# A change to a kernel

A Trainium2 kernel in raw Bass. Each change is traced through the code before it is run; then its result is given, and at the end why.

## The inputs

From the reference program:

~~~python
D_MODEL = 2048
BATCH = 1
SEQ = 256
DEPTH = 1
CHUNK = 64
EPS = 1e-6
M_HEADS = 4
M_DV = 256
M_DQK = 128
M_WIDTH = M_HEADS * M_DV
M_QK_WIDTH = M_HEADS * M_DQK
C_WIDTH = 1024
C_GROUPS = 8
C_KERNEL = 3
D_FF = 5504
F_KERNEL = 3
SPLIT_SIZES = (M_QK_WIDTH, M_QK_WIDTH, M_WIDTH, M_WIDTH, M_HEADS, M_HEADS,
               C_WIDTH, C_WIDTH, C_WIDTH, D_MODEL, D_MODEL)
IN_WIDTH = sum(SPLIT_SIZES)
F_GATE_OFFSET = 2 * M_QK_WIDTH + 2 * M_WIDTH + M_HEADS
N_META = 16
POOL_WIDTH = D_MODEL
POOL_WINDOWS = (2, 4, 8, 16)
POOL_GROUPS = len(POOL_WINDOWS)
POOL_GROUP_DIM = POOL_WIDTH // POOL_GROUPS
LRU_WIDTH = D_MODEL
LRU_HEAD_DIM = 256
LRU_HEADS = LRU_WIDTH // LRU_HEAD_DIM
CONV_WIDTH = 4
LRU_C = 8.0
D_FF_2 = 4 * D_MODEL
NORM_EPS = 1e-6
IN_SPLITS = (POOL_WIDTH,
             POOL_WIDTH + LRU_WIDTH,
             POOL_WIDTH + 2 * LRU_WIDTH,
             POOL_WIDTH + 2 * LRU_WIDTH + D_MODEL)
IN_COLS = POOL_WIDTH + 2 * LRU_WIDTH + 2 * D_MODEL
def setup_inputs(seed=0):
    out = dict(first_inputs(seed))
    for name, value in second_inputs(seed + 1).items():
        if name != "x":
            out[name + "_2"] = value
    return out
def setup_inputs(seed=0):
    import zlib
    import numpy as np
    out = dict(_drawn_inputs(seed))
    spreads = {}
    factors = {'mlstm_head_g': 8.0,
     'norm_ffn_g': 3.693,
     'ffn_conv_b': 3.738,
     'norm1_g_2': 5.058,
     'pool_scale_2': 18.8,
     'conv_b_2': 12.913,
     'gate_a_b_2': 200.0,
     'gate_x_b_2': 200.0,
     'norm2_g_2': 14.487,
     'final_g_2': 22.031}
    for name, (base, spread) in spreads.items():
        noise = np.random.default_rng([zlib.crc32(name.encode()), seed]).standard_normal(out[name].shape)
        drawn = base * np.exp(spread * noise) if base else spread * noise
        out[name] = __import__('jax').numpy.asarray(drawn.astype(out[name].dtype))
    for name, factor in factors.items():
        out[name] = (out[name] * factor).astype(out[name].dtype)
    return out
~~~

## The kernel

This version passes the check below. Parts that the changes do not touch are left out, as marked.

~~~python
import concourse.bass as bass
from concourse import mybir
from contextlib import ExitStack
F32 = mybir.dt.float32
F32R = mybir.dt.float32r
ALU = mybir.AluOpType
ACT = mybir.ActivationFunctionType
AX = mybir.AxisListType
ds = bass.ds
P = 128
D = 2048
T = 256
NT = D // P
META = 16
TM = META + T
GW = 4
CK = 4
NC = GW * P
HALF = CK // 2 * NC
RAW = 4
SLOTS = 4
AHEAD = 3
HEADS, DQK, DV = 4, 128, 256
GATE_COL = 3072
FF_TILES = 43
FF2_TILES = 64
LRU_TILES = NT
EPS = 1e-6
NEG = -1e30
class Phase:
    def __init__(self, name, groups, chunks, unroll=False):
        self.name, self.groups, self.chunks, self.unroll = name, groups, chunks, unroll
        self.bodies = groups // 2
# ... lines 34 to 47 left out
        ph = Phase(name, groups, chunks, name in unrolled)
        ph.g0, ph.c0 = g, c
# ... lines 50 to 54 left out
STAGES = [
# ... lines 56 to 62 left out
COLUMN = {}
# ... lines 64 to 68 left out
def build(nc, a, out):
    PH, GROUPS, CHUNKS = plan()
    ctx = ExitStack()
    with ctx:
        def sb(name, shape, dt=F32, stack=ctx):
            return stack.enter_context(nc.sbuf_tensor(name, shape, dt))
        sems = {}
        def sem(name):
            if name not in sems:
                sems[name] = ctx.enter_context(nc.semaphore(name))
            return sems[name]
# ... lines 80 to 93 left out
        work = sb("work", [P, 8752])
# ... lines 95 to 97 left out
        psum = ctx.enter_context(nc.psum_tensor("psum", [P, 8, 512], F32))
        def view(t, at, *shape):
            n = 1
            for s in shape:
                n *= s
            v = t[:, at:at + n]
            if len(shape) == 2:
                v = v.rearrange("p (a b) -> p a b", b=shape[1])
            return v
        def col(name, i=0):
            return cols[:, COLUMN[name][0] + i:COLUMN[name][0] + i + 1]
        def dcol(name, i):
            return cols[:, ds(COLUMN[name][0] + i, 1)]
        ysum = view(work, 4112, GW, T)
# ... lines 112 to 114 left out
        my = view(misc, 0, GW, T)
        ms = view(misc, 1024, GW, T)
# ... lines 117 to 145 left out
        lam = [sb(f"lam_{j}", [P, NT]) for j in range(4)]
        mask = work[:, 8336:8336 + T]
        onecol = sb("onecol", [P, HEADS, HEADS])
        chunk_loaded = [sem(f"chunk_loaded_{r}") for r in range(RAW)]
        hi_ready, lo_ready, half_used = sem("hi_ready"), sem("lo_ready"), sem("half_used")
        low_copied, psum_freed = sem("low_copied"), sem("psum_freed")
        C_GATES = PH["lru_gates"].c0
        NO_LOW = ("lru_in", "pool_in", "lru_gates")
        n = 0
        for ph in PH.values():
            ph.lc0 = n
            if ph.name not in NO_LOW:
                n += ph.groups
        def loaded_value(c4, gates):
            return 16 * (c4 + 1) + (16 if gates else 0)
        def by_tiles(w):
            return w.rearrange("(k p) n -> p k n", p=P)
# ... lines 163 to 170 left out
        SOURCE = {
# ... lines 172 to 180 left out
        UP_FIRST = {"up_0": 0, "up_1": 16, "up_2": 32, "up_3": 40}
        block = ctx.enter_context(nc.Block())
        def HB(ph):
            return int(4 * ph.chunks)
        def chunk_value(ph, i, loc):
            if isinstance(i, int):
                half = 2 * ph.c0 + HB(ph) * i + loc
                return 16 * (half // 2 // RAW + 1) + (16 if half // 2 >= C_GATES else 0)
            first = ph.c0 // RAW + (HB(ph) // 2 // RAW) * i
            return 16 * (first + loc // 2 // RAW + 1) + (16 if ph.c0 >= C_GATES else 0)
        def last_of_all(ph, i, loc):
            return 2 * ph.c0 + HB(ph) * i + loc >= 2 * CHUNKS
        final_phase = PH["mlp2_3"]
        def half_number(ph, i, loc):
            return 2 * ph.c0 + HB(ph) * i + loc if isinstance(i, int) else loc
        def loop(eng, ph, body):
            if ph.unroll or ph is final_phase:
                for i in range(ph.bodies):
                    body(i)
            else:
                with eng.Fori(0, ph.bodies) as i:
                    body(i)
        STAGE_DMAS = sum(len(r) for r in STAGES)
        @block.sync
        def _(sp):
            sp.dma_start(x_nat, a["x"][0].rearrange("(t p) n -> p t n", p=P)).then_inc(sem("x_loaded"), 16)
            def load(c, c_slot, dst_cols, src):
                if not (isinstance(c, int) and c < RAW):
                    sp.wait_ge(lo_ready, 2 * c - 2 * RAW + 2)
                kt, n = src.shape[1], src.shape[2]
                dst = raw[:, c_slot % RAW, :].rearrange("p (k n) -> p k n", n=dst_cols)[:, 0:kt, 0:n]
                sp.dma_start(dst, src).then_inc(chunk_loaded[c_slot % RAW], 16)
            def load_group(ph, body, i, s):
                nch = ph.chunks
                per_body = 2 * nch
                if ph.name.startswith("up"):
                    tiles = 3 if ph.name == "up_3" else GW
                    first = UP_FIRST[ph.name] * P + s * FF_TILES * P
                    w, k0, c_first = W_up, 0, first
                    column, n = c_first + i * NC, tiles * P
                else:
                    w, k0, c_first = SOURCE[ph.name]
                    column, n = c_first + (2 * i + s) * NC, NC
                for j in range(nch):
                    kt = min(CK, w.shape[1] - k0 - CK * j)
                    cl = s * nch + j
                    load(ph.c0 + per_body * i + cl, cl + (body * per_body if ph.unroll else 0), NC,
                         w[:, k0 + CK * j:k0 + CK * j + kt, ds(column, n)])
            for ph in PH.values():
                if ph.name == "lru_gates":
                    for q in range(4):
                        sp.wait_ge(lo_ready, 2 * (ph.c0 + q) - 2 * RAW + 2)
                        for s, w in enumerate((W_ga, W_gx)):
                            sp.dma_start(raw[:, q, s * HALF:(s + 1) * HALF].rearrange("p (k n) -> p k n", n=256),
                                         w[:, 4 * q:4 * q + 4, :]).then_inc(chunk_loaded[q], 16)
                elif ph.name == "pool_mix":
                    for g in range(4):
                        load(ph.c0 + g, g, NC, W_pool[g])
                elif ph.unroll or ph.name == "qkvo":
                    for i in range(ph.bodies):
                        for s in range(2):
                            load_group(ph, i, i, s)
                else:
                    with sp.Fori(0, ph.bodies) as i:
                        for s in range(2):
                            load_group(ph, 0, i, s)
            for t in range(2):
                sp.wait_ge(sem("out_copied"), 4 * t + 4)
                sp.dma_start(out[0, t * P:(t + 1) * P, :], out_nat[:, t, :]).then_inc(sem("out_stored"), 16)
            sp.wait_ge(sem("out_stored"), 32)
        @block.gpsimd
        def _(pool):
            pool.memset(ident[:, :], 0.0).then_inc(sem("const_cleared"), 1)
            pool.memset(mask, 0.0).then_inc(sem("const_cleared"), 1)
            pool.memset(onecol[:, :, :], 0.0).then_inc(sem("const_cleared"), 1)
            pool.memset(ones[:, :], 1.0).then_inc(sem("ones_ready"), 1)
            pool.memset(eps[:, :], EPS).then_inc(sem("ones_ready"), 1)
            pool.wait_ge(sem("const_cleared"), 3)
            pool.affine_select(out=ident[:, :], in_=ident[:, :], compare_op=ALU.not_equal, fill=1.0,
                               base=0, pattern=[[-1, P]], channel_multiplier=1).then_inc(sem("consts_ready"), 1)
            pool.affine_select(out=mask, in_=mask, compare_op=ALU.is_ge, fill=NEG,
                               base=0, pattern=[[1, T]], channel_multiplier=-1).then_inc(sem("consts_ready"), 1)
            pool.affine_select(out=onecol[:, :, :], in_=onecol[:, :, :], compare_op=ALU.not_equal, fill=1.0,
                               base=0, pattern=[[1, HEADS], [-1, HEADS]], channel_multiplier=0).then_inc(sem("consts_ready"), 1)
        @block.tensor
        def _(pe):
            mm = nc.tensor.matmul
            def spread_row(hd):
                return ident[0:HEADS, hd:hd + 1].to_broadcast([HEADS, P])
            pe.wait_ge(sem("consts_ready"), 3)
            pe.wait_ge(sem("stage_loaded"), STAGE_DMAS * 16)
            for s, rows in enumerate(STAGES):
                nr = sum(n for _, n in rows)
                last = nc.tensor.transpose(psum[:, 4 + s // 4, (s % 4) * P:(s % 4) * P + nr],
# ... lines 275 to 291 left out
            def norm_total(n):
                pe.wait_ge(sem("squares_summed"), 4 * n + 4)
                for q in range(4):
                    last = mm(psum[:, 0, 0:T], ones[:, 0:P], part[:, q, :], start=(q == 0), stop=(q == 3))
                last.then_inc(sem("norm_total"), 1)
            def group(ph, i, s, body, rhs, kts, tiles=GW, waits=()):
                g = ph.g0 + 2 * i + s
                pe.wait_ge(psum_freed, g + 1)
                nh = int(2 * ph.chunks)
                for k in range(nh):
                    if k % 2 == 0 and k // 2 < len(waits):
                        pe.wait_ge(*waits[k // 2])
                    hl = s * nh + k + (body * 2 * nh)
                    pe.wait_ge(lo_ready, 2 * ph.c0 + (2 * nh) * i + s * nh + k + 1)
                    hi = whi[:, hl % SLOTS, :].rearrange("p (k n) -> p k n", n=NC)
                    lo = wlo[:, hl % SLOTS, :].rearrange("p (k n) -> p k n", n=NC)
# ... lines 308 to 343 left out
            def run(name, rhs, kts=NT, tiles=(GW, GW), waits=()):
                ph = PH[name]
                if ph.unroll:
                    for i in range(ph.bodies):
                        for s in range(2):
                            group(ph, i, s, i, rhs, kts, tiles[s], waits)
                else:
                    with pe.Fori(0, ph.bodies) as i:
                        for s in range(2):
                            group(ph, i, s, 0, rhs, kts, tiles[s], waits)
            def from_hn(kt):
                return hn[:, kt, META:META + 2 * T]
            def norm_waits(n):
                return [(sem("norm_split"), 4 * n + q + 1) for q in range(4)]
# ... lines 358 to 384 left out
            def score(hd):
                if hd == 0:
                    pe.wait_ge(sem("z_made"), 1)
                if hd >= 2:
                    pe.wait_ge(sem("st_made"), hd - 1)
                o = psum[:, 6 + hd % 2, :]
                mm(o[:, 0:T], qkvo[:, 4 + hd, 0:P], qkvo[:, hd, :], start=True, stop=True)
                mm(o[:, T:T + P], qkvo[:, 4 + hd, P:T], qkvo[:, hd, P:T], start=True, stop=True)\
                    .then_inc(sem("scores_made"), 1)
            def squares_of(hd):
                pe.wait_ge(sem("num_squared"), hd + 1)
                for v in range(2):
                    last = mm(psum[0:HEADS, 5, 0:T], onecol[:, hd, :], num_sq[hd % 2][:, v, :],
                              start=(hd == 0 and v == 0), stop=(hd == HEADS - 1 and v == 1))
                last.then_inc(sem("squares_used"), 1)
# ... lines 400 to 425 left out
            run("mix_gate", from_hn)
            run("branch_m", lambda kt: act[:, kt, :], kts=8, waits=[(sem("hm_split"), 1), (sem("hm_split"), 2)])
            run("branch_c", lambda kt: act[:, 8 + kt, :], kts=8, waits=[(sem("conv_split"), 1), (sem("conv_split"), 2)])
            run("out1", from_hn, waits=[(sem("merged_split"), q + 1) for q in range(4)])
            norm_total(1)
            from_act = lambda kt: act[:, kt, :]
            run("up_0", from_hn, waits=norm_waits(1))
            run("down_0", from_act, waits=[(sem("ff_split"), q + 1) for q in range(4)])
            run("up_1", from_hn)
            run("down_1", from_act, waits=[(sem("ff_split"), q + 5) for q in range(4)])
            run("up_2", from_hn)
            run("up_3", from_hn, tiles=(3, 3))
            run("down_2", from_act, kts=11, waits=[(sem("ff_split"), q + 9) for q in range(3)])
            norm_total(2)
            norm_total(3)
            for q in range(4):
                pe.wait_ge(sem("norm_split"), 4 * 2 + q + 1)
            pe.wait_ge(sem("lo2_made"), 5)
            for name in ("lru_in", "pool_in"):
# ... lines 445 to 454 left out
            for q in range(4):
                pe.wait_ge(sem("xc_split"), q + 1)
                xq = xc_parts[q % 2]
                for s in range(2):
                    g = ph.g0 + 2 * q + s
                    pe.wait_ge(psum_freed, g + 1)
                    H = 2 * ph.c0 + 2 * q + s
# ... lines 462 to 464 left out
                    for m in range(GW):
                        o = psum[:, 4 * s + m, 0:TM]
                        w = slice(m % 2 * P, (m % 2 + 1) * P)
                        for k in range(2):
# ... lines 469 to 471 left out
                            last = mm(o, lo[:, m // 2, k, w], xq[:, kt, 0:TM], start=False, stop=(k == 1))
                    last.then_inc(half_used, 1)
            run("gelu", from_hn)
            ph = PH["pool_mix"]
            for i in range(2):
                for s in range(2):
                    g4 = 2 * i + s
                    group(ph, i, s, i, lambda kt: act[:, 4 * g4 + kt, :], 4, waits=[(sem("pool_split"), g4 + 1)])
            run("pool_gate", from_hn)
            run("lru_gate", from_hn)
            run("out2", from_act, waits=[(sem("merged2_split"), q + 1) for q in range(4)])
            norm_total(4)
            for q in range(4):
                run(f"mlp1_{q}", from_hn, waits=norm_waits(3) if q == 0 else ())
                run(f"mlp2_{q}", from_act, waits=[(sem("mlp_split"), 4 * q + j + 1) for j in range(4)])
            norm_total(5)
            for t in range(2):
                for q in range(4):
                    pe.wait_ge(sem("final_made"), q + 1)
                    for f in range(4):
                        last = nc.tensor.transpose(psum[:, 4 * t + q, f * P:(f + 1) * P],
# ... lines 493 to 495 left out
        def _(ac):
            A = nc.scalar.activation
            def rows(src, r):
                return src.rearrange("(r p) -> r p", p=P)[0:r, :]
# ... lines 500 to 522 left out
                .then_inc(sem("gate_b_loaded"), 16)
            def split(ph, i, loc):
                hc = 2 * ph.c0 + HB(ph) * i + loc
                n = half_number(ph, i, loc)
                ac.wait_ge(chunk_loaded[n // 2 % RAW], chunk_value(ph, i, loc))
                if not (isinstance(hc, int) and hc < SLOTS):
                    ac.wait_ge(half_used, hc - SLOTS + 1)
                A(whi[:, n % SLOTS, :], raw[:, n // 2 % RAW, n % 2 * HALF:(n % 2 + 1) * HALF], ACT.Copy)\
                    .then_inc(hi_ready, 1)
            def splits(ph, i, s):
                n = HB(ph) // 2
                for k in range(n):
                    loc = AHEAD + s * n + k
                    if not isinstance(i, int) or not last_of_all(ph, i, loc):
                        split(ph, i, loc)
            def low(ph, i, s, bias=None, tiles=GW):
                ac.wait_ge(half_used, HB(ph) * i + 2 * ph.c0 + (s + 1) * (HB(ph) // 2))
                ac.wait_ge(psum_freed, ph.g0 + 2 * i + s + 2)
                if bias is None:
                    A(lowc[:, 0:tiles, :], psum[:, 4 * s:4 * s + tiles, T:2 * T], ACT.Copy).then_inc(low_copied, 1)
                else:
                    for m in range(tiles):
                        last = A(lowc[:, m, :], psum[:, 4 * s + m, T:2 * T], ACT.Identity,
                                 bias=dcol(bias[0], bias[1] + GW * (2 * i + s) + m))
                    last.then_inc(low_copied, 1)
            def run(name, bias=None, tiles=GW, after=None, wide=False):
                ph = PH[name]
                def body(i):
                    for s in range(2):
                        splits(ph, i, s)
                        if not wide:
                            low(ph, i, s, bias, tiles)
                        if after:
                            after(ph, i, s)
                loop(ac, ph, body)
            def square(n, q):
                if n or q:
                    ac.wait_ge(sem("squares_summed"), 4 * n + q)
                A(squares, h[:, 4 * q:4 * q + 4, :], ACT.Square).then_inc(sem("squared"), 1)
            def norm(n, split_at=None):
                ac.wait_ge(sem("norm_total"), n + 1)
                A(rstd[:, :], psum[:, 0, 0:T], ACT.Sqrt, bias=eps[:, 0:1], scale=1.0 / D).then_inc(sem("norm_root"), 1)
                if split_at is not None:
                    for q in range(4):
                        ac.wait_ge(sem("norm_made"), 4 * split_at + q + 1)
                        A(hn[:, 4 * q:4 * q + 4, META:META + T], normed[q % 2], ACT.Copy).then_inc(sem("norm_hi"), 1)
# ... lines 569 to 627 left out
            def mix_sigmoid(ph, i, s):
                ac.wait_ge(psum_freed, ph.g0 + 2 * i + s + 3)
                t = mix_gate[:, ds(GW * (2 * i + s), GW), :]
                A(t, t, ACT.Sigmoid).then_inc(sem("mix_gate_ready"), 1)
            run("mix_gate", bias=("b_in_b", 24), after=mix_sigmoid)
            run("branch_m")
            def merged_high(ph, i, s):
                g = 2 * i + s
                ac.wait_ge(sem("merged"), g + 1)
                A(hn[:, ds(GW * g, GW), META:META + T], mix_gate[:, ds(GW * g, GW), :], ACT.Copy)\
                    .then_inc(sem("merged_hi"), 1)
            run("branch_c", after=merged_high)
            def squares_after(base, n):
                def f(ph, i, s):
                    g = 2 * i + s
                    ac.wait_ge(sem("h_added"), base + g + 1)
                    ac.wait_ge(sem("squares_summed"), 4 * n + g)
                    A(squares, h[:, ds(GW * g, GW), :], ACT.Square).then_inc(sem("squared"), 1)
                return f
            run("out1", after=squares_after(0, 1))
            norm(1, 1)
            def up_after(first, base, tiles=GW):
                def f(ph, i, s):
                    b = base + i
                    ac.wait_ge(psum_freed, ph.g0 + 2 * i + s + 3)
                    for m in range(tiles):
                        t = s * FF_TILES + first + GW * i + m
                        last = A(up_conv[s][:, m, :], up_pad[s][:, m, 2:2 + T], ACT.Identity,
                                 bias=dcol("ffn_conv_b", t), scale=dcol("ffn_w2", t))
                    last.then_inc(sem("ff_tap"), 1)
                    if s == 0:
                        ac.wait_ge(sem("ff_conv"), 2 * b + 1)
                        A(ysum[:, 0:tiles, :], up_conv[0][:, 0:tiles, :], ACT.Sigmoid).then_inc(sem("ff_sigmoid"), 1)
                    else:
                        ac.wait_ge(sem("ff_made"), b + 1)
                        A(act[:, ds(first % 16 + GW * i, tiles), 0:T], normed[0][:, 0:tiles, :], ACT.Copy)\
                            .then_inc(sem("ff_hi"), 1)
# ... lines 665 to 678 left out
            for f in range(NT):
                if f == 0:
                    ac.wait_ge(psum_freed, PH["pool_in"].g0 + 2)
                A(xc[:, f, :], lru_pad[:, f, 3:3 + TM], ACT.Identity,
                  bias=col("conv_b_2", f), scale=col("conv_w_2", 3 * NT + f)).then_inc(sem("lru_tap"), 1)
            def xc_high(q):
                ac.wait_ge(sem("xc_made"), 4 * q + 4)
                if q >= 2:
                    ac.wait_ge(half_used, 2 * PH["lru_gates"].c0 + 2 * (q - 2) + 2)
                A(xc_parts[q % 2][:, :, 0:TM], xc[:, 4 * q:4 * q + 4, :], ACT.Copy).then_inc(sem("xc_hi"), 1)
            xc_high(0)
            xc_high(1)
            run("pool_in", wide=True)
            ph = PH["lru_gates"]
            for q in range(4):
                for s in range(2):
                    splits(ph, q, s)
                for s, (dst, bias) in enumerate(((z_q, "gate_a_b_2"), (i_q, "gate_x_b_2"))):
                    ac.wait_ge(half_used, 2 * ph.c0 + 2 * q + s + 1)
                    if q:
                        ac.wait_ge(sem("lru_scanned"), q)
                    for m in range(GW):
                        last = A(dst[:, m, :], psum[:, 4 * s + m, 0:TM], ACT.Sigmoid, bias=col(bias, 4 * q + m))
                    last.then_inc(sem("gate_sigmoid"), 1)
                ac.wait_ge(sem("log_a_made"), q + 1)
# ... lines 704 to 712 left out
            def gelu(ph, i, s):
                g = 2 * i + s
                ac.wait_ge(psum_freed, ph.g0 + g + 3)
                A(ms, my, ACT.Square).then_inc(sem("gelu_square"), 1)
                ac.wait_ge(sem("gelu_inner"), 2 * g + 2)
                A(ms, ms, ACT.Sigmoid, scale=1.5957691216057308).then_inc(sem("gelu_sigmoid"), 1)
            run("gelu", after=gelu)
            run("pool_mix")
            def gate_sig(name):
                def f(ph, i, s):
                    ac.wait_ge(psum_freed, ph.g0 + 2 * i + s + 3)
                    A(ms, my, ACT.Sigmoid).then_inc(sem(name), 1)
                return f
            def lru_after(ph, i, s):
                g = 2 * i + s
                gate_sig("lru_gate_sigmoid")(ph, i, s)
                ac.wait_ge(sem("merged2"), g + 1)
                A(act[:, ds(GW * g, GW), 0:T], pool_v[:, ds(GW * g, GW), META:TM], ACT.Copy).then_inc(sem("merged2_hi"), 1)
# ... lines 731 to 733 left out
            norm(4, 3)
            def mlp_high(base):
                def f(ph, i, s):
                    g = 2 * i + s
                    ac.wait_ge(sem("mlp_made"), base + g + 1)
                    A(act[:, ds(GW * g, GW), 0:T], normed[0], ACT.Copy).then_inc(sem("mlp_hi"), 1)
                return f
# ... lines 741 to 745 left out
                for q in range(4):
                    ac.wait_ge(sem("out_turned"), 4 * t + q + 1)
                    A(out_nat[:, t, q * 512:(q + 1) * 512], psum[:, 4 * t + q, :], ACT.Copy).then_inc(sem("out_copied"), 1)
        @block.vector
        def _(ve):
            V = nc.vector
            chain = [0]
            def link(ins):
                chain[0] += 1
                ins.then_inc(sem("vector_chain"), 1)
                ve.wait_ge(sem("vector_chain"), chain[0])
            def split(ph, i, loc):
                n = half_number(ph, i, loc)
                ve.wait_ge(hi_ready, 2 * ph.c0 + HB(ph) * i + loc + 1)
                V.tensor_tensor(wlo[:, n % SLOTS, :], raw[:, n // 2 % RAW, n % 2 * HALF:(n % 2 + 1) * HALF],
                                whi[:, n % SLOTS, :].bitcast(F32), ALU.subtract).then_inc(lo_ready, 1)
            def splits(ph, i, s):
                n = HB(ph) // 2
                for k in range(n):
                    loc = AHEAD + s * n + k
                    if not isinstance(i, int) or not last_of_all(ph, i, loc):
                        split(ph, i, loc)
            def total(ph, i, s, dst, tiles=GW, unused=None):
                if unused is not None:
                    ve.wait_ge(*unused)
                ve.wait_ge(low_copied, ph.lc0 + 2 * i + s + 1)
                V.tensor_tensor(dst, psum[:, 4 * s:4 * s + tiles, 0:T], lowc[:, 0:tiles, :], ALU.add)\
                    .then_inc(psum_freed, 1)
            def totalled(ph, i, s):
                ve.wait_ge(psum_freed, ph.g0 + 2 * i + s + 3)
            def run(name, evac):
                ph = PH[name]
                def body(i):
                    for s in range(2):
                        splits(ph, i, s)
                        evac(ph, i, s)
                loop(ve, ph, body)
            def reduce_quarter(n, g):
                ve.wait_ge(sem("squared"), 4 * n + g + 1)
                V.tensor_reduce(part[:, ds(g, 1), :].rearrange("p o t -> p (o t)"), squares.rearrange("p k t -> p t k"),
                                AX.X, ALU.add).then_inc(sem("squares_summed"), 1)
            def low_of(dst, src, high, done):
                V.tensor_tensor(dst, src, high.bitcast(F32), ALU.subtract).then_inc(done, 1)
            H_ADDED = {1: 4, 2: 16, 4: 20, 5: 36}
            def norm(n, g_name, split_at=None, in_place=None, wide=False):
                ve.wait_ge(sem("norm_root"), n + 1)
                if n in H_ADDED:
                    ve.wait_ge(sem("h_added"), H_ADDED[n])
                if n == 0:
                    ve.sem_inc(psum_freed, 1)
                link(V.reciprocal(rstd[:, :], rstd[:, :]))
                if split_at is None:
                    for q in range(4):
                        for m in range(GW):
                            t = h[:, 4 * q + m, :]
                            last = V.scalar_tensor_tensor(t, t, col(g_name, 4 * q + m), rstd[:, :], ALU.mult, ALU.mult)
                        last.then_inc(in_place, 1)
                    return
                def make(q):
                    if q >= 2:
                        ve.wait_ge(sem("norm_split"), 4 * split_at + q - 1)
                        if n == 0:
                            ve.wait_ge(sem("if_used"), q - 1)
                    for m in range(GW):
                        last = V.scalar_tensor_tensor(normed[q % 2][:, m, :], h[:, 4 * q + m, :],
                                                      col(g_name, 4 * q + m), rstd[:, :], ALU.mult, ALU.mult)
                    last.then_inc(sem("norm_made"), 1)
                make(0)
                for q in range(4):
                    if q + 1 < 4:
                        make(q + 1)
                    ve.wait_ge(sem("norm_hi"), 4 * split_at + q + 1)
                    high = hn[:, 4 * q:4 * q + 4, META:META + T]
                    if wide:
                        low_of(lo2[:, 4 * q:4 * q + 4, META:TM], normed[q % 2], high, sem("lo2_made"))
                    low_of(hn[:, 4 * q:4 * q + 4, META + T:META + 2 * T], normed[q % 2], high, sem("norm_split"))
# ... lines 822 to 941 left out
                low_of(act[:, 8 + 4 * q:12 + 4 * q, T:2 * T], conv_in[:, 8 + 4 * q:12 + 4 * q, :],
                       act[:, 8 + 4 * q:12 + 4 * q, 0:T], sem("conv_split"))
            ve.wait_ge(sem("conv_split"), 2)
            run("mix_gate", lambda ph, i, s: total(ph, i, s, mix_gate[:, ds(GW * (2 * i + s), GW), :]))
            def branch_m(ph, i, s):
                g = 2 * i + s
                total(ph, i, s, my, unused=(sem("mixed_m"), g))
                totalled(ph, i, s)
                ve.wait_ge(sem("mix_gate_ready"), 8)
                t = mix_gate[:, ds(GW * g, GW), :]
                V.tensor_tensor(t, t, my, ALU.mult).then_inc(sem("mixed_m"), 1)
            run("branch_m", branch_m)
            def branch_c(ph, i, s):
                g = 2 * i + s
                ve.wait_ge(sem("mixed_m"), 4)
                total(ph, i, s, my, unused=(sem("merged"), g))
                totalled(ph, i, s)
                V.tensor_tensor(ms, mix_gate[:, ds(GW * g + NT, GW), :], my, ALU.mult).then_inc(sem("mixed_c"), 1)
                ve.wait_ge(sem("mixed_c"), g + 1)
                t = mix_gate[:, ds(GW * g, GW), :]
                V.tensor_tensor(t, t, ms, ALU.add).then_inc(sem("merged"), 1)
                ve.wait_ge(sem("merged_hi"), g + 1)
                low_of(hn[:, ds(GW * g, GW), META + T:META + 2 * T], t, hn[:, ds(GW * g, GW), META:META + T],
                       sem("merged_split"))
            run("branch_c", branch_c)
            def residual(base, n=None):
                def f(ph, i, s):
                    g = 2 * i + s
                    total(ph, i, s, ysum, unused=(sem("h_added"), base + g))
                    totalled(ph, i, s)
                    t = h[:, ds(GW * g, GW), :]
                    V.tensor_tensor(t, t, ysum, ALU.add).then_inc(sem("h_added"), 1)
                    if n is not None:
                        reduce_quarter(n, g)
                return f
            run("out1", residual(0, 1))
            norm(1, "norm_ffn_g", split_at=1)
            for s in range(2):
                V.memset(up_pad[s][:, :, 0:2], 0.0).then_inc(sem("up_cleared"), 1)
            ve.wait_ge(sem("up_cleared"), 2)
            def up(first, base, tiles=GW):
                def f(ph, i, s):
                    b = base + i
                    total(ph, i, s, up_pad[s][:, 0:tiles, 2:2 + T], tiles)
                    totalled(ph, i, s)
                    ve.wait_ge(sem("ff_tap"), 2 * b + s + 1)
                    for k in (1, 0):
                        for m in range(tiles):
                            t = s * FF_TILES + first + GW * i + m
                            last = V.scalar_tensor_tensor(up_conv[s][:, m, :], up_pad[s][:, m, k:k + T],
                                                          dcol(f"ffn_w{k}", t), up_conv[s][:, m, :], ALU.mult, ALU.add)
                        if k:
                            last.then_inc(sem("ff_conv_step"), 1)
                            ve.wait_ge(sem("ff_conv_step"), 2 * b + s + 1)
                    last.then_inc(sem("ff_conv"), 1)
                    if s == 0:
                        return
                    ve.wait_ge(sem("ff_conv"), 2 * b + 2)
                    ve.wait_ge(sem("ff_sigmoid"), b + 1)
                    V.tensor_tensor(ysum[:, 0:tiles, :], up_conv[0][:, 0:tiles, :], ysum[:, 0:tiles, :], ALU.mult)\
                        .then_inc(sem("ff_silu"), 1)
                    ve.wait_ge(sem("ff_silu"), b + 1)
                    ve.wait_ge(sem("ff_split"), b)
                    V.tensor_tensor(normed[0][:, 0:tiles, :], ysum[:, 0:tiles, :], up_conv[1][:, 0:tiles, :], ALU.mult)\
                        .then_inc(sem("ff_made"), 1)
                    ve.wait_ge(sem("ff_hi"), b + 1)
                    dst = act[:, ds(first % 16 + GW * i, tiles), :]
                    low_of(dst[:, :, T:2 * T], normed[0][:, 0:tiles, :], dst[:, :, 0:T], sem("ff_split"))
                return f
# ... lines 1011 to 1021 left out
            ve.wait_ge(sem("block_out"), 4)
            norm(3, "norm1_g_2", split_at=2, wide=True)
            V.memset(lru_pad[:, :, 0:3], 0.0).then_inc(sem("lru_cleared"), 1)
            def copy_wide(dst):
                def f(ph, i, s):
                    g = 2 * i + s
                    ve.wait_ge(half_used, 2 * ph.c0 + HB(ph) * i + (s + 1) * (HB(ph) // 2))
                    V.tensor_copy(dst(g), psum[:, 4 * s:4 * s + 4, 0:TM]).then_inc(psum_freed, 1)
                return f
            run("lru_in", copy_wide(lambda g: lru_pad[:, ds(GW * g, GW), 3:3 + TM]))
            totalled(PH["lru_in"], 1, 1)
            ve.wait_ge(sem("lru_cleared"), 1)
            for q in range(4):
# ... lines 1035 to 1044 left out
            def xc_low(q):
                ve.wait_ge(sem("xc_hi"), q + 1)
                x = xc_parts[q % 2]
                low_of(x[:, :, TM:2 * TM], xc[:, 4 * q:4 * q + 4, :], x[:, :, 0:TM], sem("xc_split"))
# ... lines 1049 to 1098 left out
                V.scalar_tensor_tensor(v[:, :, META:TM], src[:, :, META:TM], 1.0 / w, v[:, :, META:TM],
                                       ALU.mult, ALU.subtract).then_inc(sem("pool_diff"), 1)
                ve.wait_ge(sem("pool_hi"), g + 1)
                low_of(act[:, 4 * g:4 * g + 4, T:2 * T], v[:, :, META:TM], act[:, 4 * g:4 * g + 4, 0:T], sem("pool_split"))
            def gelu(ph, i, s):
                g = 2 * i + s
                total(ph, i, s, my, unused=(sem("lru_out"), g))
                totalled(ph, i, s)
                ve.wait_ge(sem("gelu_square"), g + 1)
                V.tensor_scalar(ms, ms, 0.044715, 1.0, ALU.mult, ALU.add).then_inc(sem("gelu_inner"), 1)
                ve.wait_ge(sem("gelu_inner"), 2 * g + 1)
                V.tensor_tensor(ms, ms, my, ALU.mult).then_inc(sem("gelu_inner"), 1)
                ve.wait_ge(sem("gelu_sigmoid"), g + 1)
                V.tensor_tensor(ms, ms, my, ALU.mult).then_inc(sem("gelu_made"), 1)
                ve.wait_ge(sem("gelu_made"), g + 1)
                t = xc[:, ds(GW * g, GW), META:TM]
                V.tensor_tensor(t, t, ms, ALU.mult).then_inc(sem("lru_out"), 1)
            run("gelu", gelu)
            def pool_mix(ph, i, s):
                g = 2 * i + s
                ve.wait_ge(sem("lru_out"), 4)
                total(ph, i, s, my, unused=(sem("pool_out"), g))
                totalled(ph, i, s)
                for m in range(GW):
                    last = V.tensor_scalar(pool_v[:, 4 * g + m, META:TM], my[:, m, :], col("pool_scale_2", 4 * g + m),
                                           None, ALU.mult)
                last.then_inc(sem("pool_out"), 1)
            run("pool_mix", pool_mix)
            def pool_gate(ph, i, s):
                g = 2 * i + s
                total(ph, i, s, my, unused=(sem("pool_out"), 4))
                ve.wait_ge(sem("pool_gate_sigmoid"), g + 1)
                t = pool_v[:, ds(GW * g, GW), META:TM]
                V.tensor_tensor(t, t, ms, ALU.mult).then_inc(sem("pool_gated"), 1)
            run("pool_gate", pool_gate)
            def lru_gate(ph, i, s):
                total(ph, i, s, my)
                g = 2 * i + s
                ve.wait_ge(sem("lru_gate_sigmoid"), g + 1)
                ve.wait_ge(sem("lru_out"), 4)
                V.tensor_tensor(mt, xc[:, ds(GW * g, GW), META:TM], ms, ALU.mult).then_inc(sem("lru_gated"), 1)
                ve.wait_ge(sem("lru_gated"), g + 1)
                ve.wait_ge(sem("pool_gated"), 4)
                t = pool_v[:, ds(GW * g, GW), META:TM]
                V.tensor_tensor(t, t, mt, ALU.add).then_inc(sem("merged2"), 1)
                ve.wait_ge(sem("merged2_hi"), g + 1)
                dst = act[:, ds(GW * g, GW), :]
                low_of(dst[:, :, T:2 * T], t, dst[:, :, 0:T], sem("merged2_split"))
            run("lru_gate", lru_gate)
            run("out2", residual(16, 4))
            norm(4, "norm2_g_2", split_at=3)
            def mlp(base):
                def f(ph, i, s):
                    g = 2 * i + s
                    total(ph, i, s, ysum, unused=(sem("h_added"), 20 + base))
                    totalled(ph, i, s)
                    ve.wait_ge(sem("mlp_split"), base + g)
                    V.scalar_tensor_tensor(normed[0], ysum, 0.0, ysum, ALU.max, ALU.mult).then_inc(sem("mlp_made"), 1)
                    ve.wait_ge(sem("mlp_hi"), base + g + 1)
                    dst = act[:, ds(GW * g, GW), :]
                    low_of(dst[:, :, T:2 * T], normed[0], dst[:, :, 0:T], sem("mlp_split"))
                return f
            for q in range(4):
# ... lines 1162 to 1164 left out
_INS = ["x", "norm_mix_g", "w_in", "b_in", "mlstm_head_g", "w_branch_m", "conv_w", "w_branch_c", "w_out",
# ... lines 1166 to 1169 left out
def kernel(**inputs):
# ... lines 1171 to 1175 left out
    for name in _INS:
        array = np.ascontiguousarray(inputs[name])
        arrays[f"in_{name}"] = array
        args[name] = nc.dram_tensor(f"in_{name}", array.shape, mybir.dt.from_np(array.dtype),
                                    kind="ExternalInput").ap()
    out = nc.dram_tensor("out", (1, T, D), F32, kind="ExternalOutput").ap()
# ... lines 1182 to 1185 left out
~~~

## The check

Each version is built for the chip and then run in the instruction-level simulator with its race detector on. The run must end, and the outputs must be finite and agree with the reference within bounds. A version can fail by a data race, a semaphore race, a deadlock, NaN or inf, wrong values, a read of memory that it has not written, or a refusal by the build. The simulator fills memory that was never written with NaN and refuses most reads of bytes that still belong to an earlier tile. The race detector takes semaphore waits and drains, with what follows from them, as order. Queue order serves between TensorE's matmuls and transposes, except in the row-tile case below; on another engine it does not order a compute instruction's write after an earlier compute instruction's read, whatever the distance. It also counts as data races, when nothing orders them, two engines on one PSUM bank and 32-partition quadrant, reads included; two matmuls from different row tiles of one tiling mode into one bank and quadrant; and two Pool instructions in which different Q7 cores both read or both write the same 16 partitions, the cores being counted from each operand's start partition. A wait on an engine's compute instruction covers its earlier compute instructions. Most reads of SBUF or PSUM bytes last written under another tensor's name are refused, padding included.

## Change 1, to the kernel above

~~~diff
--- before.py
+++ after.py
@@ -149,6 +149,7 @@
         chunk_loaded = [sem(f"chunk_loaded_{r}") for r in range(RAW)]
         hi_ready, lo_ready, half_used = sem("hi_ready"), sem("lo_ready"), sem("half_used")
         low_copied, psum_freed = sem("low_copied"), sem("psum_freed")
+        STARTS_AT_ONE = ("h_added", "mixed_m", "merged", "lru_out", "ff_split", "mlp_split")
         C_GATES = PH["lru_gates"].c0
         NO_LOW = ("lru_in", "pool_in", "lru_gates")
         n = 0
@@ -265,6 +266,7 @@
         @block.tensor
         def _(pe):
             mm = nc.tensor.matmul
+            pe.sem_inc(half_used, 1)
             def spread_row(hd):
                 return ident[0:HEADS, hd:hd + 1].to_broadcast([HEADS, P])
             pe.wait_ge(sem("consts_ready"), 3)
@@ -430,12 +432,12 @@
             norm_total(1)
             from_act = lambda kt: act[:, kt, :]
             run("up_0", from_hn, waits=norm_waits(1))
-            run("down_0", from_act, waits=[(sem("ff_split"), q + 1) for q in range(4)])
+            run("down_0", from_act, waits=[(sem("ff_split"), 1 + q + 1) for q in range(4)])
             run("up_1", from_hn)
-            run("down_1", from_act, waits=[(sem("ff_split"), q + 5) for q in range(4)])
+            run("down_1", from_act, waits=[(sem("ff_split"), 1 + q + 5) for q in range(4)])
             run("up_2", from_hn)
             run("up_3", from_hn, tiles=(3, 3))
-            run("down_2", from_act, kts=11, waits=[(sem("ff_split"), q + 9) for q in range(3)])
+            run("down_2", from_act, kts=11, waits=[(sem("ff_split"), 1 + q + 9) for q in range(3)])
             norm_total(2)
             norm_total(3)
             for q in range(4):
@@ -483,7 +485,7 @@
             norm_total(4)
             for q in range(4):
                 run(f"mlp1_{q}", from_hn, waits=norm_waits(3) if q == 0 else ())
-                run(f"mlp2_{q}", from_act, waits=[(sem("mlp_split"), 4 * q + j + 1) for j in range(4)])
+                run(f"mlp2_{q}", from_act, waits=[(sem("mlp_split"), 1 + 4 * q + j + 1) for j in range(4)])
             norm_total(5)
             for t in range(2):
                 for q in range(4):
@@ -526,7 +528,7 @@
                 n = half_number(ph, i, loc)
                 ac.wait_ge(chunk_loaded[n // 2 % RAW], chunk_value(ph, i, loc))
                 if not (isinstance(hc, int) and hc < SLOTS):
-                    ac.wait_ge(half_used, hc - SLOTS + 1)
+                    ac.wait_ge(half_used, 1 + hc - SLOTS + 1)
                 A(whi[:, n % SLOTS, :], raw[:, n // 2 % RAW, n % 2 * HALF:(n % 2 + 1) * HALF], ACT.Copy)\
                     .then_inc(hi_ready, 1)
             def splits(ph, i, s):
@@ -536,7 +538,7 @@
                     if not isinstance(i, int) or not last_of_all(ph, i, loc):
                         split(ph, i, loc)
             def low(ph, i, s, bias=None, tiles=GW):
-                ac.wait_ge(half_used, HB(ph) * i + 2 * ph.c0 + (s + 1) * (HB(ph) // 2))
+                ac.wait_ge(half_used, 1 + HB(ph) * i + 2 * ph.c0 + (s + 1) * (HB(ph) // 2))
                 ac.wait_ge(psum_freed, ph.g0 + 2 * i + s + 2)
                 if bias is None:
                     A(lowc[:, 0:tiles, :], psum[:, 4 * s:4 * s + tiles, T:2 * T], ACT.Copy).then_inc(low_copied, 1)
@@ -633,14 +635,14 @@
             run("branch_m")
             def merged_high(ph, i, s):
                 g = 2 * i + s
-                ac.wait_ge(sem("merged"), g + 1)
+                ac.wait_ge(sem("merged"), 1 + g + 1)
                 A(hn[:, ds(GW * g, GW), META:META + T], mix_gate[:, ds(GW * g, GW), :], ACT.Copy)\
                     .then_inc(sem("merged_hi"), 1)
             run("branch_c", after=merged_high)
             def squares_after(base, n):
                 def f(ph, i, s):
                     g = 2 * i + s
-                    ac.wait_ge(sem("h_added"), base + g + 1)
+                    ac.wait_ge(sem("h_added"), 1 + base + g + 1)
                     ac.wait_ge(sem("squares_summed"), 4 * n + g)
                     A(squares, h[:, ds(GW * g, GW), :], ACT.Square).then_inc(sem("squared"), 1)
                 return f
@@ -684,7 +686,7 @@
             def xc_high(q):
                 ac.wait_ge(sem("xc_made"), 4 * q + 4)
                 if q >= 2:
-                    ac.wait_ge(half_used, 2 * PH["lru_gates"].c0 + 2 * (q - 2) + 2)
+                    ac.wait_ge(half_used, 1 + 2 * PH["lru_gates"].c0 + 2 * (q - 2) + 2)
                 A(xc_parts[q % 2][:, :, 0:TM], xc[:, 4 * q:4 * q + 4, :], ACT.Copy).then_inc(sem("xc_hi"), 1)
             xc_high(0)
             xc_high(1)
@@ -694,7 +696,7 @@
                 for s in range(2):
                     splits(ph, q, s)
                 for s, (dst, bias) in enumerate(((z_q, "gate_a_b_2"), (i_q, "gate_x_b_2"))):
-                    ac.wait_ge(half_used, 2 * ph.c0 + 2 * q + s + 1)
+                    ac.wait_ge(half_used, 1 + 2 * ph.c0 + 2 * q + s + 1)
                     if q:
                         ac.wait_ge(sem("lru_scanned"), q)
                     for m in range(GW):
@@ -749,6 +751,8 @@
         @block.vector
         def _(ve):
             V = nc.vector
+            for name in STARTS_AT_ONE:
+                ve.sem_inc(sem(name), 1)
             chain = [0]
             def link(ins):
                 chain[0] += 1
@@ -790,7 +794,7 @@
             def norm(n, g_name, split_at=None, in_place=None, wide=False):
                 ve.wait_ge(sem("norm_root"), n + 1)
                 if n in H_ADDED:
-                    ve.wait_ge(sem("h_added"), H_ADDED[n])
+                    ve.wait_ge(sem("h_added"), 1 + H_ADDED[n])
                 if n == 0:
                     ve.sem_inc(psum_freed, 1)
                 link(V.reciprocal(rstd[:, :], rstd[:, :]))
@@ -945,7 +949,7 @@
             run("mix_gate", lambda ph, i, s: total(ph, i, s, mix_gate[:, ds(GW * (2 * i + s), GW), :]))
             def branch_m(ph, i, s):
                 g = 2 * i + s
-                total(ph, i, s, my, unused=(sem("mixed_m"), g))
+                total(ph, i, s, my, unused=(sem("mixed_m"), 1 + g))
                 totalled(ph, i, s)
                 ve.wait_ge(sem("mix_gate_ready"), 8)
                 t = mix_gate[:, ds(GW * g, GW), :]
@@ -953,8 +957,8 @@
             run("branch_m", branch_m)
             def branch_c(ph, i, s):
                 g = 2 * i + s
-                ve.wait_ge(sem("mixed_m"), 4)
-                total(ph, i, s, my, unused=(sem("merged"), g))
+                ve.wait_ge(sem("mixed_m"), 1 + 4)
+                total(ph, i, s, my, unused=(sem("merged"), 1 + g))
                 totalled(ph, i, s)
                 V.tensor_tensor(ms, mix_gate[:, ds(GW * g + NT, GW), :], my, ALU.mult).then_inc(sem("mixed_c"), 1)
                 ve.wait_ge(sem("mixed_c"), g + 1)
@@ -967,7 +971,7 @@
             def residual(base, n=None):
                 def f(ph, i, s):
                     g = 2 * i + s
-                    total(ph, i, s, ysum, unused=(sem("h_added"), base + g))
+                    total(ph, i, s, ysum, unused=(sem("h_added"), 1 + base + g))
                     totalled(ph, i, s)
                     t = h[:, ds(GW * g, GW), :]
                     V.tensor_tensor(t, t, ysum, ALU.add).then_inc(sem("h_added"), 1)
@@ -1001,7 +1005,7 @@
                     V.tensor_tensor(ysum[:, 0:tiles, :], up_conv[0][:, 0:tiles, :], ysum[:, 0:tiles, :], ALU.mult)\
                         .then_inc(sem("ff_silu"), 1)
                     ve.wait_ge(sem("ff_silu"), b + 1)
-                    ve.wait_ge(sem("ff_split"), b)
+                    ve.wait_ge(sem("ff_split"), 1 + b)
                     V.tensor_tensor(normed[0][:, 0:tiles, :], ysum[:, 0:tiles, :], up_conv[1][:, 0:tiles, :], ALU.mult)\
                         .then_inc(sem("ff_made"), 1)
                     ve.wait_ge(sem("ff_hi"), b + 1)
@@ -1025,7 +1029,7 @@
             def copy_wide(dst):
                 def f(ph, i, s):
                     g = 2 * i + s
-                    ve.wait_ge(half_used, 2 * ph.c0 + HB(ph) * i + (s + 1) * (HB(ph) // 2))
+                    ve.wait_ge(half_used, 1 + 2 * ph.c0 + HB(ph) * i + (s + 1) * (HB(ph) // 2))
                     V.tensor_copy(dst(g), psum[:, 4 * s:4 * s + 4, 0:TM]).then_inc(psum_freed, 1)
                 return f
             run("lru_in", copy_wide(lambda g: lru_pad[:, ds(GW * g, GW), 3:3 + TM]))
@@ -1102,7 +1106,7 @@
                 low_of(act[:, 4 * g:4 * g + 4, T:2 * T], v[:, :, META:TM], act[:, 4 * g:4 * g + 4, 0:T], sem("pool_split"))
             def gelu(ph, i, s):
                 g = 2 * i + s
-                total(ph, i, s, my, unused=(sem("lru_out"), g))
+                total(ph, i, s, my, unused=(sem("lru_out"), 1 + g))
                 totalled(ph, i, s)
                 ve.wait_ge(sem("gelu_square"), g + 1)
                 V.tensor_scalar(ms, ms, 0.044715, 1.0, ALU.mult, ALU.add).then_inc(sem("gelu_inner"), 1)
@@ -1116,7 +1120,7 @@
             run("gelu", gelu)
             def pool_mix(ph, i, s):
                 g = 2 * i + s
-                ve.wait_ge(sem("lru_out"), 4)
+                ve.wait_ge(sem("lru_out"), 1 + 4)
                 total(ph, i, s, my, unused=(sem("pool_out"), g))
                 totalled(ph, i, s)
                 for m in range(GW):
@@ -1135,7 +1139,7 @@
                 total(ph, i, s, my)
                 g = 2 * i + s
                 ve.wait_ge(sem("lru_gate_sigmoid"), g + 1)
-                ve.wait_ge(sem("lru_out"), 4)
+                ve.wait_ge(sem("lru_out"), 1 + 4)
                 V.tensor_tensor(mt, xc[:, ds(GW * g, GW), META:TM], ms, ALU.mult).then_inc(sem("lru_gated"), 1)
                 ve.wait_ge(sem("lru_gated"), g + 1)
                 ve.wait_ge(sem("pool_gated"), 4)
@@ -1150,9 +1154,9 @@
             def mlp(base):
                 def f(ph, i, s):
                     g = 2 * i + s
-                    total(ph, i, s, ysum, unused=(sem("h_added"), 20 + base))
+                    total(ph, i, s, ysum, unused=(sem("h_added"), 1 + 20 + base))
                     totalled(ph, i, s)
-                    ve.wait_ge(sem("mlp_split"), base + g)
+                    ve.wait_ge(sem("mlp_split"), 1 + base + g)
                     V.scalar_tensor_tensor(normed[0], ysum, 0.0, ysum, ALU.max, ALU.mult).then_inc(sem("mlp_made"), 1)
                     ve.wait_ge(sem("mlp_hi"), base + g + 1)
                     dst = act[:, ds(GW * g, GW), :]
~~~

### Trace

1. The hunks, in order.
 - Setup: adds the tuple `STARTS_AT_ONE` of six semaphore names: h_added, mixed_m, merged, lru_out, ff_split, mlp_split.
 - TensorE start: `pe.sem_inc(half_used, 1)`.
 - TensorE: the `ff_split` waits of down_0, down_1 and down_2, and the `mlp_split` waits of mlp2, gain 1.
 - ScalarE `split` and `low`: the `half_used` waits gain 1.
 - ScalarE `merged_high` (merged) and `squares_after` (h_added) gain 1.
 - ScalarE `xc_high` and the lru_gates loop: the `half_used` waits gain 1.
 - VectorE start: one `ve.sem_inc` for each of the six names.
 - VectorE `norm` (h_added), `branch_m` (mixed_m), `branch_c` (mixed_m, merged), `residual` (h_added), `up` (ff_split), `copy_wide` (half_used), `gelu`, `pool_mix`, `lru_gate` (lru_out) and `mlp` (h_added, mlp_split) gain 1.
 - No buffer, bank, slot index or shape changes.

2. Builder legality. `ve.sem_inc(psum_freed, 1)` already uses this call on an engine; `pe` is another engine handle. The six names are made through `sem(name)`, which returns the existing handle or creates it. All six are used elsewhere, so the number of semaphores stays the same. A register expression after `1 +` has the same form as `2 * ph.c0 + HB(ph) * i`. The test `isinstance(hc, int)` still sees the old `hc`.

3. half_used, producers. Printed producers are `last.then_inc(half_used, 1)` in the lru_gates loop; those of group and group_wide are in left-out lines. All belong to TensorE. The new increment is TensorE's first instruction, so half number H finished means 1 + H + 1 where it was H + 1. Can a matmul's increment arrive before the bump? The sequencer handles the bump before it reads the first matmul, so every matmul increment comes later.

4. half_used, consumers by number.
 - `split` at hc = 0..2 has no wait. At hc = 4 the value is 1 + 4 - 4 + 1 = 2, that is the bump plus half 0. Slot 0 of `whi` is then free.
 - At hc = 100 the value is 98: the bump plus 97 halves, through half 96, the slot's previous user.
 - `low` with c0 = C, i = 0, s = 0 and four chunks: HB = 16, value 1 + 2C + 8. That is every half through the group's eighth.
 - `copy_wide` has the same form.
 - lru_gates with q = 0, s = 0: 1 + 2·c0 + 1, after the first half. With q = 3, s = 1 it is 1 + 2·c0 + 8.
 - `xc_high(2)`: 1 + 2·c0 + 2, after both halves of q = 0, which read `xc_parts[0]`.
 Each is the old wait shifted by exactly one. VectorE `split` waits on `hi_ready`, and that ScalarE copy stands behind the half_used wait, so `wlo` is covered too. No printed half_used wait remains unshifted.

5. h_added. `residual` increments once per group. For out1 with g = 0 the wait is 1, met by the bump; g = 1 waits for 2, after the first add. `squares_after(0, 1)` at g = 0 waits for 2: could the bump alone pass it? No, the bump gives 1 and the add gives 2. `norm(1)` waits for 5, the bump plus four adds. out2 uses base 16: g = 3 waits for 20, and `norm(4)` for 21. `mlp(base)` waits for 1 + 20 + base; with base = 12 that is 33, the bump, 20 adds and three mlp2 phases of four. `norm(5)` waits for 37, the bump plus 36. The down-phase calls are in left-out lines, but they reach h_added through the printed `residual` if they use it; direct waits there cannot be judged.

6. mixed_m and merged. `branch_m` at g = 0 waits for 1 and at g = 3 for 4, the bump plus three. `branch_c` waits for mixed_m 5, all four products. Its merged wait at g = 2 is 3, and `merged_high` at g = 2 waits for 4, after the third add. The `merged_split`, `merged_hi` and `merged2` semaphores are other names, not bumped, and their waits are unchanged. That matches.

7. ff_split. Eleven b values: up_0 gives 0..3, up_1 4..7, up_2 8..9, up_3 10. The producer `low_of(..., sem("ff_split"))` brings it from 1 to 12. At b = 0 VectorE waits for 1; at b = 10 for 11. down_0 waits for 2..5, down_1 for 6..9, down_2 for 10..12. The last, 12, is reachable and needs every increment, so neither an early read of `act` nor a stall follows.

8. mlp_split. q = 0: TensorE waits for 2..5. q = 3, j = 3: 1 + 12 + 3 + 1 = 17, the bump plus sixteen. VectorE at base 12, g = 3 waits for 16, after fifteen splits. Both agree. `mlp_made` and `mlp_hi` are not bumped and keep base + g + 1.

9. lru_out. `gelu` waits for 1 + g, `pool_mix` and `lru_gate` for 5, the bump plus four products. The read of `xc` in `lru_gate` therefore follows all four writes.

10. Can different increments meet one wait? Each of the six is raised in printed code only by VectorE, and half_used only by TensorE. The VectorE bumps are the queue's first instructions. The PSUM page of the Trainium skill warns that a sequencer increment is no completion signal for earlier instructions; here nothing earlier stands on either queue, and no wait uses the bump as proof of work. A wait for 1 is met by the bump, where the old wait was for 0 and guarded nothing. Later increments cannot replace it, since they are dispatched after it.

11. Cross-engine start: TensorE, waiting for ff_split 2, or ScalarE, waiting for half_used 2, may begin before the bumps. That only delays them; the bumps wait for nothing, so no cycle forms.

12. Weighing. Every printed wait on the seven semaphores is shifted by one, and each has exactly one added increment at its producer's head. The riskiest access is the ScalarE rewrite of a `whi` slot, closed by `ac.wait_ge(half_used, 1 + hc - SLOTS + 1)` with the bump first on TensorE. The remaining risk is an unshifted wait in left-out lines. The forecast is a pass.

Verdict before the run: it passes the check (chance of passing: 91 in 100).

### Result

The version passed the check.

## Why change 1 passed

A near version failed with a data race:

~~~text
RaceCondition: Single-core race (core 0)
WRITE(work) without proper synchronization with prior op READ(work) which is Activation instruction #351, but this WRITE is only synchronized with Activation instructions through #350.
Prior Instruction I-13120 : ACT Activation out=[dt.float32r@hn_set:R[Activation_tmp_13118][[8448, 128], [528, 4], [1, 256]]] in=[dt.float32@work_set:R[Activation_tmp_13110][[8752, 128], [1, 1024]], 0, 1, 0] func=ActivationFunctionType.Copy  update:S[merged_hi]++1
[cut]
~~~

From that version to this one:

~~~diff
--- before.py
+++ after.py
@@ -954,5 +954,5 @@
                 ve.wait_ge(sem("mix_gate_ready"), 8)
                 t = mix_gate[:, ds(GW * g, GW), :]
-                V.tensor_tensor(t, t, my, ALU.mult).then_inc(sem("mixed_m"), 1 + 1)
+                V.tensor_tensor(t, t, my, ALU.mult).then_inc(sem("mixed_m"), 1)
             run("branch_m", branch_m)
             def branch_c(ph, i, s):
@@ -964,5 +964,5 @@
                 ve.wait_ge(sem("mixed_c"), g + 1)
                 t = mix_gate[:, ds(GW * g, GW), :]
-                V.tensor_tensor(t, t, ms, ALU.add).then_inc(sem("merged"), 1 + 1)
+                V.tensor_tensor(t, t, ms, ALU.add).then_inc(sem("merged"), 1)
                 ve.wait_ge(sem("merged_hi"), g + 1)
                 low_of(hn[:, ds(GW * g, GW), META + T:META + 2 * T], t, hn[:, ds(GW * g, GW), META:META + T],
@@ -975,5 +975,5 @@
                     totalled(ph, i, s)
                     t = h[:, ds(GW * g, GW), :]
-                    V.tensor_tensor(t, t, ysum, ALU.add).then_inc(sem("h_added"), 1 + 1)
+                    V.tensor_tensor(t, t, ysum, ALU.add).then_inc(sem("h_added"), 1)
                     if n is not None:
                         reduce_quarter(n, g)
@@ -1117,5 +1117,5 @@
                 ve.wait_ge(sem("gelu_made"), g + 1)
                 t = xc[:, ds(GW * g, GW), META:TM]
-                V.tensor_tensor(t, t, ms, ALU.mult).then_inc(sem("lru_out"), 1 + 1)
+                V.tensor_tensor(t, t, ms, ALU.mult).then_inc(sem("lru_out"), 1)
             run("gelu", gelu)
             def pool_mix(ph, i, s):
~~~

The easiest place to break is the count behind each shifted wait: one starting increment, then steps of one. For `merged`, `ve.sem_inc(sem(name), 1)` gives 1, and the four adds in `branch_c` give 2, 3, 4, 5. `merged_high` waits for `1 + g + 1`, so its read of `mix_gate` at g = 1 needs 3, the second add.

The line that keeps this right is `V.tensor_tensor(t, t, ms, ALU.add).then_inc(sem("merged"), 1)`. The near version had `1 + 1` there, giving 1, 3, 5, 7, 9. The wait for 3 was then met after the first add, so the ScalarE read for g = 1 was not ordered with the second add's write. The message names a ScalarE Copy from `work` to `hn` that raises `merged_hi`, which is `merged_high`, and a WRITE ordered only through #350, not #351. The writer is cut off; likely it is that VectorE add. The other three doubled increments (`mixed_m`, `h_added`, `lru_out`) are not what this message shows; each alone was not run.

The deciding rule, from the check's text, is that semaphore waits give order. The arithmetic is in the code: a wait shifted by one needs one extra increment in all, not one per producer.

On a chip. No chip run of this version is shown, and a pass in the simulator leaves that open.

The trace in hindsight. The forecast was right. Step 6 decided it: `merged_high` at g = 2 waits for 4, the starting increment plus three adds. Recounts agree: 98 for half 100, 33 for `mlp` at base 12, 12 for the last `ff_split` wait, 17 for the last `mlp_split` wait.

Step 12 ranked the `whi` slot as riskiest, while the near version broke at `merged`, which step 6 had already closed.

Steps 3, 5 and 12 rested in part on left-out lines: the `half_used` increments in `group` and `group_wide`, and the down-phase use of `residual`. The pass settles the doubt about an unshifted wait there, as far as the simulator goes.

To carry over. Where a semaphore is given a starting increment and its waits are raised by the same amount, check that the producers' own step is unchanged, and list the values reached beside each wait, especially at the second trip, where a doubled step first lets a consumer through early.
